# A change to a kernel

A Trainium2 kernel in raw Bass. Each change is traced through the code before it is run; then its result is given, and at the end why.

## The inputs

From the reference program:

~~~python
D_MODEL = 1024
BATCH = 1
SEQ = 512
DEPTH = 1
DEC_BATCH = 1
DEC_SEQ = 64
PAST_LEN = 128
CHUNK = 64
D_MIX = D_MODEL
POOL_WIDTH = D_MIX // 2
POOL_WINDOWS = (2, 4, 8, 16)
POOL_GROUPS = len(POOL_WINDOWS)
POOL_GROUP = POOL_WIDTH // POOL_GROUPS
POOL_HIST = max(POOL_WINDOWS) - 1
GLA_HEADS = 4
GLA_DV = (D_MIX - POOL_WIDTH) // GLA_HEADS
GLA_DK = GLA_DV // 2
GATE_RANK = 16
GATE_NORMALIZER = 16.0
N_IN = POOL_WIDTH + 2 * GLA_HEADS * GLA_DK + 2 * GLA_HEADS * GLA_DV + GATE_RANK
SPLITS = (POOL_WIDTH,
          POOL_WIDTH + GLA_HEADS * GLA_DK,
          POOL_WIDTH + 2 * GLA_HEADS * GLA_DK,
          POOL_WIDTH + 2 * GLA_HEADS * GLA_DK + GLA_HEADS * GLA_DV,
          POOL_WIDTH + 2 * GLA_HEADS * GLA_DK + 2 * GLA_HEADS * GLA_DV)
NUM_EXPERTS = 32
TOP_K = 4
EXPERT_FF = D_MODEL
SWIGLU_LIMIT = 7.0
SWIGLU_ALPHA = 1.702
MOE_BLOCK = 128
LN_EPS = 1e-5
RMS_EPS = 1e-6
kernel_name = "hybrid_pool_gla_moe_stream_step"
_drawn_inputs = setup_inputs
def setup_inputs(seed: int = 0) -> dict:
    key = jax.random.key(seed)
    ks = jax.random.split(key, 24)
    beta = (8.0 * DEPTH) ** -0.25
    nrm = lambda kk, shape, s: jax.random.normal(kk, shape, jnp.float32) * s
    return {
        "x_prompt": nrm(ks[0], (BATCH, SEQ, D_MODEL), 1.0),
        "x_sample": nrm(ks[1], (DEC_BATCH, DEC_SEQ, D_MODEL), 1.0),
        "state_pool": nrm(ks[2], (DEPTH, DEC_BATCH, POOL_HIST, POOL_WIDTH), 1.0),
        "state_gla": nrm(ks[3], (DEPTH, DEC_BATCH, GLA_HEADS, GLA_DK, GLA_DV), 1.0),
        "w_in": nrm(ks[4], (DEPTH, D_MODEL, N_IN), D_MODEL ** -0.5),
        "w_pool": nrm(ks[5], (DEPTH, POOL_GROUPS, POOL_GROUP, POOL_GROUP), POOL_GROUP ** -0.5),
        "pool_scale": 1.0 + nrm(ks[6], (DEPTH, POOL_WIDTH), 0.02),
        "w_gate_up": nrm(ks[7], (DEPTH, GATE_RANK, GLA_HEADS * GLA_DK), GATE_RANK ** -0.5),
        "b_gate": nrm(ks[8], (DEPTH, GLA_HEADS * GLA_DK), 0.01),
        "gla_norm_w": 1.0 + nrm(ks[9], (DEPTH, GLA_DV), 0.02),
        "w_out": nrm(ks[10], (DEPTH, D_MIX, D_MODEL), beta * D_MIX ** -0.5),
        "ln1_g": 1.0 + nrm(ks[11], (DEPTH, D_MODEL), 0.02),
        "ln1_b": nrm(ks[12], (DEPTH, D_MODEL), 0.01),
        "w_router": nrm(ks[13], (DEPTH, D_MODEL, NUM_EXPERTS), D_MODEL ** -0.5),
        "b_router": nrm(ks[14], (DEPTH, NUM_EXPERTS), 0.01),
        "w_gu": nrm(ks[15], (DEPTH, NUM_EXPERTS, D_MODEL, 2 * EXPERT_FF), D_MODEL ** -0.5),
        "b_gu": nrm(ks[16], (DEPTH, NUM_EXPERTS, 2 * EXPERT_FF), 0.01),
        "w_down": nrm(ks[17], (DEPTH, NUM_EXPERTS, EXPERT_FF, D_MODEL), beta * EXPERT_FF ** -0.5),
        "b_down": nrm(ks[18], (DEPTH, NUM_EXPERTS, D_MODEL), 0.01),
        "ln2_g": 1.0 + nrm(ks[19], (DEPTH, D_MODEL), 0.02),
        "ln2_b": nrm(ks[20], (DEPTH, D_MODEL), 0.01),
    }
def setup_inputs(seed=0):
    import zlib
    import numpy as np
    out = dict(_drawn_inputs(seed))
    spreads = {}
    factors = {'pool_scale': 2.768,
     'b_gate': 7.911,
     'b_router': 2.938,
     'b_gu': 8.0,
     'b_down': 8.0,
     'ln2_g': 2.834,
     'ln2_b': 5.898}
    for name, (base, spread) in spreads.items():
        noise = np.random.default_rng([zlib.crc32(name.encode()), seed]).standard_normal(out[name].shape)
        drawn = base * np.exp(spread * noise) if base else spread * noise
        out[name] = __import__('jax').numpy.asarray(drawn.astype(out[name].dtype))
    for name, factor in factors.items():
        out[name] = (out[name] * factor).astype(out[name].dtype)
    return out
~~~

## The kernel

This version passes the check below. Parts that the changes do not touch are left out, as marked.

~~~python
import concourse.bass as bass
from concourse import mybir
from contextlib import ExitStack
F32 = mybir.dt.float32
I32 = mybir.dt.int32
U32 = mybir.dt.uint32
F16 = mybir.dt.float16
ALU = mybir.AluOpType
ACT = mybir.ActivationFunctionType
AX = mybir.AxisListType
P = 128
D = 1024
KT = D // P
PROMPT, SAMPLE = 512, 64
TOK = PROMPT + SAMPLE
TILES = 5
ROWS = [P, P, P, P, SAMPLE]
CHUNK = 64
NCH = TOK // CHUNK
HEADS, DK, DV = 4, 64, 128
HIST = 15
GROUPS = 4
RANK = 16
SEG_S = 16 + PROMPT
EXTW = SEG_S + 16 + SAMPLE
# ... lines 26 to 30 left out
SLOT = 4096
RING = 8
PER = 6
UNROLL = 4
ALPHA = 2.0 ** 0.25
LN_EPS, RMS_EPS = 1e-5, 1e-6
GATE_NORM = 16.0
LIMIT, SWISH = 7.0, 1.702
W_UP, X_UP = 1024.0, 256.0
ROW_BUFS = 4
BUFS = 8
DOWN = 1.0 / (W_UP * X_UP)
CLAMP = 80.0 * GATE_NORM
def build(nc, x_prompt, x_sample, state_pool, state_gla, w_in, w_pool, pool_scale, w_gate_up,
# ... lines 45 to 47 left out
    with ExitStack() as ctx:
        def sem(name):
            return ctx.enter_context(nc.semaphore(name))
        ring = ctx.enter_context(nc.sbuf_tensor("ring", [P, RING * SLOT], F32))
        work = ctx.enter_context(nc.sbuf_tensor("work", [P, 20408], F32))
        bank = [ctx.enter_context(nc.psum_tensor(f"bank{i}", [P, 512], F32)) for i in range(4)]
        wide = [ctx.enter_context(nc.psum_tensor(f"wide{i}", [P, 1024], F32)) for i in range(2)]
        banks = bank + [wide[0][:, 0:512], wide[0][:, 512:1024], wide[1][:, 0:512],
# ... lines 56 to 58 left out
        def slot(s, a, b):
            return ring[:, s * SLOT:(s + 1) * SLOT].rearrange("p (a b) -> p a b", a=a)
        cursor = [0]
        def take(n, at=None):
            if at is None:
                at = cursor[0]
                cursor[0] += n
                assert cursor[0] <= 20408, cursor[0]
            return work[:, at:at + n]
# ... lines 68 to 72 left out
        wr_sb = take(KT * E).rearrange("p (k e) -> p k e", e=E)
# ... lines 74 to 82 left out
        A = cursor[0]
        xh, xl = [take(KT * TOK // 2).bitcast(F16).rearrange("p (k t) -> p k t", k=KT) for _ in range(2)]
        ext = take(GROUPS * EXTW).rearrange("p (g t) -> p g t", g=GROUPS)
        qk_at = cursor[0]
        qk = take(4 * TOK).rearrange("p (m t) -> p m t", m=4)
        dec_at = cursor[0]
        G = take(2 * TOK).rearrange("p (m t) -> p m t", m=2)
        B = take(2 * TOK).rearrange("p (m t) -> p m t", m=2)
        X = take(2 * TOK).rearrange("p (m t) -> p m t", m=2)
        r_at = cursor[0]
        r = take(TILES * 512).rearrange("p (t e) -> p t e", t=TILES)
        wglr = take(KT * RANK).rearrange("p (k r) -> p k r", k=KT)
        glr_hl = [take(KT * RANK // 2).bitcast(F16).rearrange("p (k r) -> p k r", k=KT) for _ in range(2)]
        auxT = take(8)
        wp_sb = take(GROUPS * P).rearrange("p (g d) -> p g d", g=GROUPS)
        causal = take(CHUNK)[0:CHUNK, :]
        rcnt = take(GROUPS * 16).rearrange("p (g t) -> p g t", g=GROUPS)
# ... lines 100 to 105 stand in the diff
        tail7 = 6 * SLOT + 5120
        glrT = ring[0:RANK, tail7:tail7 + TOK]
        wgu16 = ring[0:RANK, tail7 + TOK:tail7 + TOK + 256]
        aux = ring[0:7, tail7 + 1920:tail7 + 1920 + P]
        hist = ring[0:HIST, tail7 + 832:tail7 + 832 + 512]
        keep = ring[:, tail7 + 1344:tail7 + 1344 + TOK]
        S_samp = ring[0:DK, 6 * SLOT + 7680:8 * SLOT].rearrange("p (h e) -> p h e", h=HEADS)
        v64 = ring[0:CHUNK, 8192:8192 + NCH * 512].rearrange("p (c e) -> p c e", c=NCH)
        kbln = ring[0:CHUNK, 12800:15104].rearrange("p (c n) -> p c n", c=NCH)
# ... lines 115 to 132 stand in the diff
        bgu_nat = take(2 * FF, r_at)[0:E, :]
        cursor[0] = A + 2304
        g1 = take(4 * BLK).rearrange("p (c s) -> p c s", c=4)
        u1 = take(4 * BLK).rearrange("p (c s) -> p c s", c=4)
        sg = take(4 * BLK).rearrange("p (c s) -> p c s", c=4)
        hm = take(KT * BLK).rearrange("p (k s) -> p k s", k=KT)
        assert cursor[0] <= A + KT * TOK
        cursor[0] = A + KT * TOK
# ... lines 141 to 147 left out
        xg = take(D)[0:BLK, :]
        def half_words(n, a):
            return take(n).bitcast(F16).rearrange("p (a b) -> p a b", a=a)
        xhi = [half_words(KT * BLK // 2, KT) for _ in range(2)]
        xlo = [half_words(KT * BLK // 2, KT) for _ in range(2)]
        split_w = [half_words(KT * P // 2, KT) for _ in range(2)]
        assert cursor[0] <= dec_at
        cursor[0] = dec_at
        split_w += [half_words(KT * P // 2, KT) for _ in range(2 * BUFS - 2)]
        whi, wlo = split_w[:BUFS], split_w[BUFS:]
        orow = take(D)[0:BLK, :]
        cur = take(2)
        cur_i = take(2).bitcast(I32)
        before = take(E * (MAXB - 1))
# ... lines 162 to 170 stand in the diff
        slot_in = [sem(f"slot_in{s}") for s in range(RING)]
        split_done, down_read = sem("split_done"), sem("down_read")
        made = sem("made")
# ... lines 174 to 179 left out
        mid_diff, mid_exp = sem("mid_diff"), sem("mid_exp")
        qd_done = sem("qd_done")
        b_exp = sem("b_exp")
# ... lines 183 to 196 stand in the diff
        h_done, h_stored = sem("h_done"), sem("h_stored")
        hT_ready, hT_out = sem("hT_ready"), sem("hT_out")
        logit_ready, top_done, top_exp = sem("logit_ready"), sem("top_done"), sem("top_exp")
        routed, ranked = sem("routed"), sem("ranked")
        pos_ready = sem("pos_ready")
        bgu_ready, bgu_out = sem("bgu_ready"), sem("bgu_out")
# ... lines 203 to 222 left out
        def parts(p):
            at = PIECES[p][3] * SLOT
            return [ring[:, at + i * SLOT // 2:at + (i + 1) * SLOT // 2].bitcast(F16)
                    .rearrange("p (k n) -> p k n", k=KT) for i in range(2)]
# ... lines 227 to 229 left out
        units += [("v", t, t * P, ROWS[t]) for t in range(TILES)]
        units += [("u", m, a, n) for m in range(4) for a, n in ((0, 512), (512, 64))]
        units += [("r", t, t * P, ROWS[t]) for t in range(TILES)]
        END = {k: max(i for i, u in enumerate(units) if u[0] == k) + 1 for k in ("glr", "qk", "gk", "u", "v", "r")}
        CH_ORDER = [0, 8, 1, 2, 3, 4, 5, 6, 7]
        U, R = END["v"], END["u"]
        MIXED = [("kbl", f) for f in range(5)] + [("unit", U), ("unit", U + 1), ("score", 0), ("score", 1)]
        MIXED += [("unit", U + 2), ("unit", U + 3), ("score", 2), ("score", 3), ("score", 4)]
        MIXED += [("unit", U + 4), ("unit", U + 5), ("chunk", 0), ("chunk", 1), ("unit", U + 6), ("unit", U + 7)]
        MIXED += [("chunk", 2), ("unit", R), ("hist", 0)]
# ... lines 240 to 247 stand in the diff
            return banks[2 + i % 2]
        def hold(eng, s, value):
            eng.wait_ge(s, value)
# ... lines 251 to 253 left out
            def step(ins):
                ins.then_inc(s, 1)
                n[0] += 1
                eng.wait_ge(s, n[0])
            return step
        block = ctx.enter_context(nc.Block())
# ... lines 260 to 266 stand in the diff
            return b * 16 + 16 * (EARLIER[i] + 1 + 3 * TURNS)
        def unit_done(n, u):
            return n * 16 + (u + 1 + BUFS)
# ... lines 270 to 278 left out
        def _(sp):
            for t in range(TILES):
                src = x_prompt[0, t * P:(t + 1) * P, :] if t < 4 else x_sample[0]
                sp.dma_start(xn[0:ROWS[t], t, :], src).then_inc(x_in[t], 16)
# ... lines 283 to 295 left out
            for p, (_, c, s, _) in enumerate(PIECES):
                for dst, src, done in loads[:N_SMALL] if p == 2 else loads[N_SMALL:] if p == 3 else []:
                    sp.dma_start(dst, src).then_inc(done, 16)
                sp.dma_start(slot(s, 8, 512), w_in[0, :, c:c + 512].rearrange("(k p) n -> p k n", p=P))\
                  .then_inc(slot_in[s], 16)
            for s in range(2):
                if s == 0:
                    sp.wait_ge(pooled, GROUPS)
                else:
                    sp.wait_ge(proj_ready, END["r"])
                sp.dma_start(slot(4 + s, 4, 1024), w_out[0, 512 * s:512 * s + 512, :]
                             .rearrange("(k p) n -> p k n", p=P)).then_inc(slot_in[4 + s], 16)
            sp.wait_ge(gates_done, 1)
            sp.dma_start(lng, ln1_g[0].partition_broadcast(P)).then_inc(ln_in, 16)
            sp.dma_start(lnb, ln1_b[0].partition_broadcast(P)).then_inc(ln_in, 16)
            def load(e, i, s):
                if i < 4:
                    c = (i % 2) * FF + (i // 2) * 512
                    src = w_gu[0, bass.ds(e, 1), :, c:c + 512].rearrange("a (k p) n -> p (a k) n", p=P)
                    sp.dma_start(slot(s, 8, 512), src).then_inc(slot_in[s], 16)
                else:
                    src = w_down[0, bass.ds(e, 1), (i - 4) * 512:(i - 3) * 512, :]\
                        .rearrange("a (k p) n -> p (a k) n", p=P)
# ... lines 319 to 325 stand in the diff
                    for i in range(PER):
                        if i < 2:
                            hold(sp, down_read, e * 2 + (i + 1))
                        else:
                            hold(sp, split_done, e * 16 + 4 * (i - 1))
                        load(e, i, piece_slot(j, i))
            sp.wait_ge(cnt_done, 1)
            more = sp.value_load(n_over_i[0:1, 0:1], min_val=0, max_val=E)
            with sp.If(more > 0):
                with sp.Fori(0, more) as b:
                    hold(sp, down_read, down_done(b + (E - 1)))
                    hold(sp, ov_known, b + 1)
                    e = sp.value_load(cur_i[0:1, 0:1], min_val=0, max_val=E - 1)
                    for i in range(PER):
                        load(e, i, i)
                hold(sp, down_read, down_done(more + (E - 1)))
            sp.wait_ge(down_read, down_done(E - 2))
            sp.dma_start(g2n, ln2_g[0].partition_broadcast(P)).then_inc(ln2_in, 16)
            sp.dma_start(b2n, ln2_b[0].partition_broadcast(P)).then_inc(ln2_in, 16)
            sp.wait_ge(layer_end, 5)
            for t in range(TILES):
                sp.dma_start(yt[0:ROWS[t], t, :], acc_dram[t * P:t * P + ROWS[t], :]).then_inc(x_in[t], 16)
            for t in range(TILES):
                sp.wait_ge(y_done, t + 1)
                dst = y_prompt[0, t * P:(t + 1) * P, :] if t < 4 else y_sample[0]
                sp.dma_start(dst, yt[0:ROWS[t], t, :]).then_inc(y_stored, 16)
            sp.wait_ge(y_stored, 16 * TILES)
            sp.wait_ge(states_out, 16 * 4)
        @block.gpsimd
        def _(pool):
# ... lines 356 to 383 left out
            pool.memset(ext[:, :, 0:16], 0.0).then_inc(made, 1)
            pool.memset(ext[:, :, SEG_S:SEG_S + 1], 0.0).then_inc(made, 1)
# ... lines 386 to 389 left out
            for g in range(GROUPS):
                u = ext[:, g, :]
                src, dst, other = u, pool_a, pool_b
                for k in range(g + 1):
                    d = 1 << k
                    lo = 2 * d - 1
# ... lines 396 to 399 left out
                pool.tensor_tensor(u[:, 16:], dst[:, 16:], u[:, 16:], ALU.subtract).then_inc(pooled, 1)
                pool.wait_ge(pooled, g + 1)
# ... lines 402 to 409 left out
            pool.wait_ge(s_done, NCH)
# ... lines 411 to 439 left out
            def scatter(n, p):
                pool.wait_ge(out_ready, n + 2)
                hold(pool, scattered, n * 16 + 32)
                pool.indirect_dma_start(acc_dram, bass.IndirectOffsetOnAxis(ap=dst_i[p], axis=0),
                                        orow, None, bounds_check=TOK + BLK - 1,
                                        compute_op=ALU.add).then_inc(scattered, 16)
# ... lines 446 to 467 left out
        def _(act):
# ... lines 469 to 501 left out
            def split_hi(j):
                p, b = j // 4, j % 4
                src = slot(PIECES[p][2], 8, 512)
                act.wait_ge(slot_in[PIECES[p][2]], 16)
                if p >= 2:
                    act.wait_ge(win_lo, 4 * (p - 1))
                act.activation(parts(p)[0][:, :, b * P:(b + 1) * P], src[:, :, b * P:(b + 1) * P], ACT.Copy,
                               scale=W_UP).then_inc(win_hi, 1)
            for t in range(TILES):
                n = ROWS[t]
                for b in range(2):
                    act.wait_ge(xT_filled, 2 * t + b + 1)
                    act.activation(xh[:, 4 * b:4 * b + 4, t * P:t * P + n], banks[b][:, 0:4 * P]
                                   .rearrange("p (k t) -> p k t", k=4)[:, :, 0:n], ACT.Copy, scale=X_UP)\
# ... lines 516 to 518 left out
            for i in range(END["gk"]):
                if i == 4:
                    act.wait_ge(small_in, 16 * N_SMALL)
                    act.activation(glr_hl[0], wglr, ACT.Copy, scale=W_UP).then_inc(glr_hi, 1)
# ... lines 523 to 532 left out
            act.activation(G, X, ACT.Exp, scale=1.0 / GATE_NORM).then_inc(act_order, 1)
            act.wait_ge(act_order, 2)
            act.activation(X, X, ACT.Exp, scale=-1.0 / GATE_NORM).then_inc(mid_exp, 1)
            evac(END["gk"] + 2)
            act.wait_ge(qd_done, 1)
            act.activation(G, B, ACT.Exp, scale=1.0 / GATE_NORM).then_inc(b_exp, 1)
            act.wait_ge(last_diff, 1)
            act.activation(X, X, ACT.Exp, scale=-1.0 / GATE_NORM).then_inc(last_exp, 1)
            for i in range(END["gk"] + 3, END["v"]):
                evac(i)
            def evac_kbl(f):
                act.wait_ge(kbl_T, f + 1)
                act.wait_ge(proj_ready, END["v"])
                c0, nc_ = 2 * f, min(2, NCH - 2 * f)
                act.activation(kbln[:, c0:c0 + nc_, :], banks[f % 2][0:CHUNK, 0:256 * nc_]
# ... lines 548 to 556 stand in the diff
                base = CHUNK * (c % 2)
                act.activation(o_nat[base:base + CHUNK, c // 2, :], banks[4 + i % 2][0:CHUNK, :], ACT.Copy)\
                   .then_inc(o_out, 1)
            for what, i in MIXED:
                if what == "kbl":
                    evac_kbl(i)
                elif what == "unit":
                    evac(i)
                elif what == "chunk":
# ... lines 566 to 577 stand in the diff
                n = ROWS[t]
                if t >= 2:
                    act.wait_ge(logit_ready, t - 1)
                for b in range(2):
                    act.wait_ge(hT_ready, 2 * t + b + 1)
                    act.activation(hT[t % 2][:, 4 * b:4 * b + 4, 0:n], banks[b][:, 0:4 * P]
                                   .rearrange("p (m t) -> p m t", m=4)[:, :, 0:n], ACT.Copy).then_inc(hT_out, 1)
            for t in range(TILES):
                n = ROWS[t]
                act.wait_ge(h_done, t + 1)
                act.dma_start(h_dram[t * P:t * P + n, :], xn[0:n, t, :]).then_inc(h_stored, 16)
                act.dma_start(acc_dram[t * P:t * P + n, :], xn[0:n, t, :]).then_inc(acc_in, 16)
                evac_hT(t)
                act.wait_ge(top_done, t + 1)
# ... lines 592 to 597 stand in the diff
                               .rearrange("p (c e) -> p e c", c=4), ACT.Copy).then_inc(bgu_out, 1)
            act.wait_ge(bgu_out, 4)
            act.nop().then_inc(layer_end, 1)
            act.wait_ge(layer_end, 4)
            def rows_hi(m, q):
                for b in range(2):
                    act.wait_ge(gT_ready, m * 2 + (b + 1))
                    act.activation(xhi[q][:, 4 * b:4 * b + 4, :], bank[b][:, 0:4 * BLK]
                                   .rearrange("p (k s) -> p k s", k=4), ACT.Copy, scale=X_UP).then_inc(gT_hi, 1)
            def hi(n, u, s, got):
                if u % 4 == 0:
                    act.wait_ge(slot_in[s], got)
                act.wait_ge(unit_used, unit_done(n, u) - BUFS)
                c = (u % 4) * P
                act.activation(whi[u % BUFS], slot(s, 8, 512)[:, :, c:c + P], ACT.Copy, scale=W_UP)\
                   .then_inc(hi_done, 1)
            def swish(n, half):
                act.wait_ge(gate_min, n * 2 + (half + 1))
                act.wait_ge(hm_done, n * 2 + (half + 2))
                act.activation(sg, g1, ACT.Sigmoid, scale=SWISH).then_inc(sig_done, 1)
            def weigh(n, p):
                act.wait_ge(down_read, down_done(n))
                act.wait_ge(scattered, n * 16 + 32)
                act.activation(orow, wide[1][0:BLK, :], ACT.Copy, scale=slots[p][:, 0:1])\
                   .then_inc(out_ready, 1)
            def act_block(it, n, j, left):
                for u in range(BUFS, 16):
                    if u == 14:
                        swish(n, 0)
                    hi(n, u, piece_slot(j, u // 4), landed(it, j, u // 4))
                swish(n, 1)
                if left > 0:
                    rows_hi(n + 1, (j + 1) % 2)
                    j1 = (j + 1) % UNROLL
                    for u in range(BUFS):
                        hi(n + 1, u, piece_slot(j1, u // 4), landed(it + (j + 1) // UNROLL, j1, u // 4))
# ... lines 634 to 650 left out
        def _(pe):
            def mm(out, w, x, start, stop):
                return pe.matmul(out, w, x, start=start, stop=stop, skip_group_check=True)
# ... lines 654 to 696 left out
            for i in range(END["v"]):
                if i == END["qk"]:
# ... lines 699 to 702 left out
                    pe.transpose(banks[0][:, 32:39], aux, ident[0:7, 0:7]).then_inc(xT_filled, 1)
# ... lines 704 to 707 left out
            def kbl_tokens(f):
# ... lines 709 to 714 left out
                last.then_inc(kbl_T, 1)
            def scores(f):
# ... lines 717 to 723 left out
                last.then_inc(att_ready, 1)
# ... lines 725 to 732 left out
            def z_product(i):
# ... lines 734 to 737 left out
                pe.wait_ge(pooled, g + 1)
                if i >= 2:
                    pe.wait_ge(z_out, i - 1)
                a, n = ((16, 512), (SEG_S + 16, 64))[i % 2]
                mm(z_bank(i)[:, 0:n], wp_sb[:, g, :], ext[:, g, a:a + n], True, True).then_inc(z_ready, 1)
            def chunk(i):
# ... lines 744 to 749 left out
                for h in range(HEADS):
                    last = mm(banks[i % 2][0:DK, h * DV:(h + 1) * DV], kbln[:, c, h * DK:(h + 1) * DK],
# ... lines 752 to 759 left out
                for h in range(HEADS):
                    o = banks[4 + i % 2][0:CHUNK, h * DV:(h + 1) * DV]
                    mm(o, attT[:, c, h, :], v64[:, c, h * DV:(h + 1) * DV], True, False)
                    last = mm(o, qb[:, h, c * CHUNK:(c + 1) * CHUNK], S[:, h, :], False, True)
                last.then_inc(o_ready, 1)
            for what, i in MIXED:
                if what == "kbl":
                    kbl_tokens(i)
                elif what == "unit":
                    unit_out(i)
                elif what == "score":
                    scores(i)
                elif what == "chunk":
                    chunk(i)
                elif what == "hist":
                    history()
                elif what == "z":
# ... lines 777 to 791 stand in the diff
            pe.wait_ge(o_out, NCH)
            pe.wait_ge(proj_out, END["r"])
            pe.wait_ge(s_done, NCH)
            mix(0, 0)
            mix(1, 0)
            for t in range(TILES):
                n = ROWS[t]
                pe.wait_ge(o_norm, t + 1)
                if t >= 2:
                    pe.wait_ge(oT_out, t - 1)
                for m in range(4):
                    last = pe.transpose(banks[t % 2][:, m * P:m * P + n], o_nat[0:n, t, m * P:(m + 1) * P],
# ... lines 804 to 809 stand in the diff
                n = ROWS[t]
                pe.wait_ge(h_done, t + 1)
                for b in range(2):
                    pe.wait_ge(hT_out, 2 * t - 1 + b) if t else pe.wait_ge(oT_out, TILES)
                    for k in range(4):
                        last = pe.transpose(banks[b][:, k * P:k * P + n],
# ... lines 816 to 820 left out
                for k in range(KT):
                    last = mm(banks[2][0:n, 0:E], hT[t % 2][:, k, 0:n], wr_sb[:, k, :], k == 0, k == KT - 1)
                last.then_inc(logit_ready, 1)
            def positions(t):
                n = ROWS[t]
# ... lines 826 to 828 left out
                for s in range(t):
                    mm(banks[3][0:n, 0:E], ones[:, 0:n], member[:, s, :], s == 0, False)
                mm(banks[3][0:n, 0:E], tri[0:n, 0:n], member[0:n, t, :], t == 0, True).then_inc(pos_ready, 1)
# ... lines 832 to 841 left out
            pe.wait_ge(mix_ready, TILES)
            pe.wait_ge(h_stored, 16 * TILES)
            pe.wait_ge(acc_in, 16 * TILES)
# ... lines 845 to 851 stand in the diff
                    pe.wait_ge(bgu_out, f - 1)
                for c in range(4):
                    last = pe.transpose(banks[f % 2][:, c * E:(c + 1) * E],
# ... lines 855 to 859 left out
            def table(m, e):
# ... lines 861 to 865 left out
                for t in range(TILES):
                    n = ROWS[t]
                    last = mm(bank[0][0:BLK, 480:483], hot[0:n, t, :], info[0:n, t, bass.ds(e, 1), :],
# ... lines 869 to 879 left out
            gate_bank = [bank[2], wide[0][:, 0:512]]
            up_bank = [bank[3], wide[0][:, 512:1024]]
            def unit(n, u, q):
                half, which = u // 8, (u // 4) % 2
# ... lines 884 to 886 left out
                if u % 4 == 0:
                    pe.wait_ge(free, n * 2 + (half + 1))
                pe.wait_ge(split_done, n * 16 + (u + 17))
                o = out[half][:, (u % 4) * BLK:(u % 4 + 1) * BLK]
                for k in range(KT):
                    mm(o, whi[u % BUFS][:, k, :], xhi[q][:, k, :], k == 0, False)
                    mm(o, whi[u % BUFS][:, k, :], xlo[q][:, k, :], False, False)
                    last = mm(o, wlo[u % BUFS][:, k, :], xhi[q][:, k, :], False, k == KT - 1)
                last.then_inc(unit_used, 1)
            def down(n, s, got):
                pe.wait_ge(out_ready, n + 1)
                pe.wait_ge(hm_done, n * 2 + 3)
                for c in range(2):
                    mm(wide[1][0:BLK, c * 512:(c + 1) * 512], chosen,
                       bd_sb[:, c * 512:(c + 1) * 512], True, False)
                for k in range(KT):
                    if k % 4 == 0:
                        pe.wait_ge(hm_done, n * 2 + (k // 4 + 3))
                        pe.wait_ge(slot_in[s[k // 4]], got[k // 4])
                    w = slot(s[k // 4], 4, 1024)
                    for c in range(2):
                        last = mm(wide[1][0:BLK, c * 512:(c + 1) * 512], hm[:, k, :],
                                  w[:, k % 4, c * 512:(c + 1) * 512], False, k == KT - 1)
# ... lines 910 to 922 left out
            for t in range(TILES):
                n = ROWS[t]
                last = mm(banks[3][:, 256:256 + E], ones[0:n, :], member[0:n, t, :], t == 0, t == TILES - 1)
            last.then_inc(cnt_ready, 1)
# ... lines 927 to 932 stand in the diff
            more = pe.value_load(n_over_i[0:1, 0:1], min_val=0, max_val=E)
            with pe.If(more > 0):
                with pe.Fori(0, more) as b:
# ... lines 936 to 943 left out
        def _(dve):
# ... lines 945 to 947 left out
            for t in range(TILES):
                n = ROWS[t]
                for b in range(2):
                    dve.wait_ge(xT_hi, 2 * t + b + 1)
                    dve.scalar_tensor_tensor(xl[:, 4 * b:4 * b + 4, t * P:t * P + n], banks[b][:, 0:4 * P]
                                             .rearrange("p (k t) -> p k t", k=4)[:, :, 0:n], X_UP,
                                             xh[:, 4 * b:4 * b + 4, t * P:t * P + n], ALU.mult, ALU.subtract)\
                       .then_inc(xT_out, 1)
            def split_lo(j):
                p, c = j // 4, slice(j % 4 * P, (j % 4 + 1) * P)
                hi, lo = parts(p)
                dve.wait_ge(win_hi, j + 1)
                dve.scalar_tensor_tensor(lo[:, :, c], slot(PIECES[p][2], 8, 512)[:, :, c], W_UP, hi[:, :, c],
                                         ALU.mult, ALU.subtract).then_inc(win_lo, 1)
            for j in range(8):
                split_lo(j)
            dve.wait_ge(glr_hi, 1)
            dve.scalar_tensor_tensor(glr_hl[1], wglr, W_UP, glr_hl[0], ALU.mult, ALU.subtract).then_inc(glr_lo, 1)
# ... lines 966 to 972 stand in the diff
                split_lo(j)
            dve.wait_ge(proj_out, END["gk"])
            dve.scalar_tensor_tensor(X, G, -1.0, G, ALU.mult, ALU.min).then_inc(gate_abs, 1)
            dve.wait_ge(gate_ln, 1)
            step(dve.scalar_tensor_tensor(G, G, 0.0, X, ALU.min, ALU.subtract))
            for m in range(2):
                step(dve.tensor_tensor_scan(B[:, m, :], keep, G[:, m, :], 0.0, ALU.mult, ALU.add))
# ... lines 980 to 982 left out
            mid = B3[:, :, CHUNK // 2 - 1:CHUNK // 2].to_broadcast([P, 2 * NCH, CHUNK])
            end = B3[:, :, CHUNK - 1:CHUNK].to_broadcast([P, 2 * NCH, CHUNK])
            step(dve.tensor_tensor(X3, B3, mid, ALU.subtract))
            dve.tensor_scalar(X, X, CLAMP, -CLAMP, ALU.min, ALU.max).then_inc(mid_diff, 1)
            dve.wait_ge(mid_exp, 1)
            for half in range(2):
                hp = slice(64 * half, 64 * half + 64)
                step(dve.tensor_tensor(kd[:, half::2, :], qk[hp, 2:4, :], X[hp, :, :], ALU.mult))
            qd_m = qd.rearrange("p c h t -> p h c t")
            q4 = qk[:, 0:2, :].rearrange("p m (c t) -> p m c t", t=CHUNK)
            for half in range(2):
                hp = slice(64 * half, 64 * half + 64)
                for m in range(2):
                    step(dve.scalar_tensor_tensor(qd_m[:, 2 * m + half], q4[hp, m], DK ** -0.5, G4[hp, m],
                                                  ALU.mult, ALU.mult))
            dve.nop().then_inc(qd_done, 1)
            dve.tensor_tensor(X3, B3, end, ALU.subtract).then_inc(last_diff, 1)
            dve.wait_ge(last_exp, 1)
            step(dve.tensor_tensor(kblT, qk[:, 2:4, :], X, ALU.mult))
            dve.wait_ge(b_exp, 1)
            for half in range(2):
                hp = slice(64 * half, 64 * half + 64)
                step(dve.scalar_tensor_tensor(qb[:, half::2, :], qk[hp, 0:2, :], DK ** -0.5, G[hp, :, :],
                                              ALU.mult, ALU.mult))
                step(dve.tensor_copy(decay[:, half::2, :], G4[hp, :, :, CHUNK - 1]))
# ... lines 1008 to 1010 left out
            def mask(f):
                c0, k = 2 * f, min(2, NCH - 2 * f)
                dve.wait_ge(att_ready, f + 1)
                dst = attT[:, c0:c0 + k, :, :].rearrange("p c h i -> p (c h) i")
                src = banks[2 + f % 2][0:CHUNK, 0:256 * k].rearrange("p (a i) -> p a i", i=CHUNK)
                step(dve.tensor_scalar(dst, src, 3e38, -3e38, ALU.min, ALU.max))
                dve.tensor_tensor(dst, dst, causal.unsqueeze(1).to_broadcast([CHUNK, 4 * k, CHUNK]),
                                  ALU.mult).then_inc(att_out, 1)
            def history():
                dve.wait_ge(state_T, 1)
                for st in range(2):
                    step(dve.tensor_copy(state_rows[:, st, :], banks[2 + st][0:HIST, :]))
                dve.nop().then_inc(state_rows_out, 1)
            def silu(t):
                n = ROWS[t]
                dve.wait_ge(proj_out, END["u"] + t + 1)
                step(dve.tensor_tensor(r[0:n, t, :], r[0:n, t, :], sig[0:n, t, :], ALU.mult))
                if t == TILES - 1:
                    dve.nop().then_inc(gates_done, 1)
            def state(i, c):
                S_old, S_new = (S_in, S_samp) if c == 8 else (S_pp[c % 2], S_pp[(c + 1) % 2])
                dve.wait_ge(su_ready, i + 1)
                if i >= 1:
                    dve.wait_ge(o_ready, i)
                for h in range(HEADS):
                    last = dve.scalar_tensor_tensor(S_new[:, h, :], S_old[:, h, :], decay[:, h, c:c + 1],
                                                    banks[i % 2][0:DK, h * DV:(h + 1) * DV], ALU.mult, ALU.add)
                last.then_inc(s_done, 1)
                dve.wait_ge(s_done, i + 1)
            def norm(t):
                n = ROWS[t]
# ... lines 1042 to 1048 stand in the diff
                                  ALU.mult, ALU.add).then_inc(ms_ready, 1)
                step(dve.tensor_tensor(o, o, r[0:n, t, :], ALU.mult))
# ... lines 1051 to 1059 stand in the diff
                    history()
                elif what == "gate":
# ... lines 1062 to 1067 stand in the diff
                    step(dve.bn_stats(small[0:n, 24 + 6 * c:30 + 6 * c], v[:, 512 * c:512 * c + 512]))
                step(dve.bn_aggr(mean, small[0:n, 24:36]))
                dve.tensor_scalar(small[0:n, 48 + t:49 + t], mean[:, 1:2], eps, None, ALU.add)\
                   .then_inc(var_ready, 1)
            def normalize(v, n, t, g, b, turn):
                step(dve.scalar_tensor_tensor(v, v, small[0:n, 40 + 2 * (t % 2):41 + 2 * (t % 2)], g[0:n, :],
                                              ALU.subtract, ALU.mult))
                dve.wait_ge(std_ready, turn + t + 1)
                return dve.scalar_tensor_tensor(v, v, small[0:n, 48 + t:49 + t], b[0:n, :], ALU.mult, ALU.add)
            def route(t):
                n = ROWS[t]
# ... lines 1079 to 1082 left out
                step(dve.tensor_tensor(lg, banks[2][0:n, 0:E], br_sb[0:n, :], ALU.add))
                step(dve.max(top, lg))
                step(dve.tensor_scalar(small[0:n, 8:9], top[:, 0:1], -1.0, None, ALU.mult))
# ... lines 1086 to 1092 left out
                step(dve.tensor_scalar(g4, g4, small[0:n, 21:22], 1.0 / ALPHA, ALU.mult, ALU.mult))
                for k in range(TOPK):
# ... lines 1095 to 1097 left out
                    else:
                        step(dve.tensor_tensor(mem, mem, hot_k, ALU.add))
                    step(dve.scalar_tensor_tensor(gate, hot_k, g4[:, k:k + 1], gate, ALU.mult, ALU.add))
                dve.nop().then_inc(routed, 1)
            def rank_tile(t):
                n = ROWS[t]
                dve.wait_ge(pos_ready, t + 1)
                step(dve.scalar_tensor_tensor(rank[0:n, t, 0:E], banks[3][0:n, 0:E], 1.0, member[0:n, t, :],
                                              ALU.add, ALU.mult))
                dve.nop().then_inc(ranked, 1)
            dve.wait_ge(ln_in, 32)
            for t in range(TILES):
# ... lines 1110 to 1119 stand in the diff
                if t >= 2:
                    rank_tile(t - 2)
            route(TILES - 1)
            rank_tile(TILES - 2)
# ... lines 1124 to 1132 left out
            def counts():
                dve.wait_ge(cnt_ready, 1)
                step(dve.tensor_copy(count, banks[3][:, 256:256 + E]))
                for j in range(MAXB - 1):
                    step(dve.tensor_scalar(over[:, :, j], count, float(BLK * (j + 1)), None, ALU.is_gt))
                step(dve.tensor_reduce(n_over[:, 0:1], over.rearrange("p e j -> p (e j)"), AX.X, ALU.add))
                dve.tensor_copy(n_over_i[:, 0:1], n_over[:, 0:1]).then_inc(cnt_done, 1)
                dve.wait_ge(cnt_done, 1)
            def onehot(m, e, first=None):
                if not isinstance(m, int) or m > 0:
                    dve.wait_ge(table_ready, m)
                for t in range(TILES):
                    n = ROWS[t]
# ... lines 1146 to 1148 left out
                    else:
                        last = dve.tensor_scalar(hot[0:n, t, :], iota1[0:n, 0:BLK], first[0:n, :], place,
                                                 ALU.add, ALU.is_equal)
# ... lines 1152 to 1164 left out
            def act_half(n, half, e):
                dve.wait_ge(unit_used, unit_done(n, 8 * half + 3))
# ... lines 1167 to 1175 left out
                dve.wait_ge(gate_free, n * 2 + (half + 3))
                dve.tensor_scalar(g1, g1, LIMIT, None, ALU.min).then_inc(gate_min, 1)
                dve.wait_ge(unit_used, unit_done(n, 8 * half + 7))
                dve.scalar_tensor_tensor(u1, tile(ub), DOWN, bias(8 + 4 * half), ALU.mult, ALU.add)\
                   .then_inc(up_free, 1)
                dve.wait_ge(up_free, n * 2 + (half + 3))
                dve.tensor_scalar(u1, u1, LIMIT, -LIMIT, ALU.min, ALU.max).then_inc(up_clip, 1)
                dve.wait_ge(up_clip, n * 2 + (half + 1))
                dve.wait_ge(gate_min, n * 2 + (half + 1))
                dve.wait_ge(sig_done, n * 2 + (half + 1))
                dve.scalar_tensor_tensor(u1, u1, 1.0, g1, ALU.add, ALU.mult).then_inc(gate_up, 1)
                dve.wait_ge(gate_up, n * 2 + (half + 1))
# ... lines 1188 to 1190 left out
                dve.tensor_tensor(hm[:, 4 * half:4 * half + 4, :], u1, sg, ALU.mult).then_inc(hm_done, 1)
# ... lines 1192 to 1198 left out
            def lo(n, u, s):
# ... lines 1200 to 1202 left out
                dve.scalar_tensor_tensor(wlo[u % BUFS], slot(s, 8, 512)[:, :, c:c + P], W_UP, whi[u % BUFS],
                                         ALU.mult, ALU.subtract).then_inc(split_done, 1)
# ... lines 1205 to 1228 left out
            with dve.If(more > 0):
# ... lines 1230 to 1233 left out
                dve.tensor_tensor_scan(before, val_one, flat, 0.0, ALU.mult, ALU.add).then_inc(ov_setup, 1)
                dve.wait_ge(ov_setup, 2)
                dve.tensor_tensor(before, before, flat, ALU.mult).then_inc(ov_setup, 1)
# ... lines 1237 to 1255 left out
            for t in range(TILES + 1):
# ... lines 1257 to 1261 left out
                if t >= 1:
                    n = ROWS[t - 1]
                    normalize(yt[0:n, t - 1, :], n, t - 1, g2n, b2n, TILES).then_inc(y_done, 1)
# ... lines 1265 to 1284 left out
~~~

## The check

Each version is built for the chip and then run in the instruction-level simulator with its race detector on. The run must end, and the outputs must be finite and agree with the reference within bounds. A version can fail by a data race, a semaphore race, a deadlock, NaN or inf, wrong values, a read of memory that it has not written, or a refusal by the build. The simulator fills memory that was never written with NaN and refuses most reads of bytes that still belong to an earlier tile. The race detector takes semaphore waits and drains, with what follows from them, as order. Queue order serves between TensorE's matmuls and transposes, except in the row-tile case below; on another engine it does not order a compute instruction's write after an earlier compute instruction's read, whatever the distance. It also counts as data races, when nothing orders them, two engines on one PSUM bank and 32-partition quadrant, reads included; two matmuls from different row tiles of one tiling mode into one bank and quadrant; and two Pool instructions in which different Q7 cores both read or both write the same 16 partitions, the cores being counted from each operand's start partition. A wait on an engine's compute instruction covers its earlier compute instructions. Most reads of SBUF or PSUM bytes last written under another tensor's name are refused, padding included.

## Change 1, to the kernel above

~~~diff
--- before.py
+++ after.py
@@ -100,6 +100,8 @@
         S_in = take(HEADS * DV)[0:DK, :].rearrange("p (h e) -> p h e", h=HEADS)
         decay = take(HEADS * NCH)[0:DK, :].rearrange("p (h c) -> p h c", h=HEADS)
         stats = take(64)
+        spare = take(512)
+        sq_at = dec_at + TILES * 512
         state_rows = take(1024)[0:HIST, :].rearrange("p (s c) -> p s c", s=2)
         xn = ring[:, 6 * SLOT:6 * SLOT + TILES * D].rearrange("p (t d) -> p t d", t=TILES)
         o_nat = ring[:, 6 * SLOT + 5120:6 * SLOT + 7680].rearrange("p (t e) -> p t e", t=TILES)
@@ -115,18 +117,24 @@
         S_pp = [ring[0:DK, 15104 + 512 * i:15616 + 512 * i].rearrange("p (h e) -> p h e", h=HEADS)
                 for i in range(2)]
         kd = ring[0:DK, 0:2304].rearrange("p (h t) -> p h t", h=HEADS)
-        qd = ring[0:DK, 2304:4608].rearrange("p (c h t) -> p c h t", c=NCH, h=HEADS)
-        qb = ring[0:DK, 4608:6912].rearrange("p (h t) -> p h t", h=HEADS)
-        kblT = ring[:, 6912:8064].rearrange("p (m t) -> p m t", m=2)
+        qd = ring[0:DK, 3584:5888].rearrange("p (c h t) -> p c h t", c=NCH, h=HEADS)
+        qb = ring[0:DK, 5888:8192].rearrange("p (h t) -> p h t", h=HEADS)
+        kblT = ring[:, 2304:3456].rearrange("p (m t) -> p m t", m=2)
         pool_a = ring[:, 16384:16384 + EXTW]
         pool_b = ring[:, 16384 + EXTW:16384 + 2 * EXTW]
         attT = qd
+        wo_words = [ring[:, 512 * i:512 * i + 512] for i in range(7)] + [spare]
+        wo_words += [ring[:, 3584 + 512 * i:4096 + 512 * i] for i in range(8)]
+        wo_hi, wo_lo = [[w.bitcast(F16) for w in wo_words[i::2]] for i in range(2)]
+        zh, zl = [take(2 * TOK, A + i * 2 * TOK).bitcast(F16).rearrange("p (k t) -> p k t", k=4)
+                  for i in range(2)]
         bguT = take((E + 1) * 16, A + TOK).rearrange("p (e f) -> p e f", f=16)
         bd_sb = take(D, A + TOK + 528)[0:E, :]
         assert TOK + 528 + D <= 2304
         hT = [take(KT * P, A + 2304 + i * KT * P).rearrange("p (k t) -> p k t", k=KT)
               for i in range(2)]
-        oT = take(4 * TOK, qk_at).rearrange("p (m t) -> p m t", m=4)
+        oh, ol = [take(2 * TOK, qk_at + i * 2 * TOK).bitcast(F16).rearrange("p (m t) -> p m t", m=4)
+                  for i in range(2)]
         sig = take(TILES * 512, dec_at).rearrange("p (t e) -> p t e", t=TILES)
         lng = take(D, dec_at)
         lnb = take(D, dec_at + D)
@@ -162,9 +170,8 @@
         val_e = take(E * (MAXB - 1))
         val_b = take(E * (MAXB - 1))
         val_one = take(E * (MAXB - 1))
-        yt = ring[:, 0:TILES * D].rearrange("p (t d) -> p t d", t=TILES)
-        g2n = ring[:, TILES * D:(TILES + 1) * D]
-        b2n = ring[:, (TILES + 1) * D:(TILES + 2) * D]
+        yt = ring[:, 2 * SLOT:2 * SLOT + TILES * D].rearrange("p (t d) -> p t d", t=TILES)
+        g2n, b2n = [ring[:, 2 * SLOT + (TILES + i) * D:2 * SLOT + (TILES + i + 1) * D] for i in range(2)]
         assert (TILES + 2) * D <= 2 * SLOT
         x_in = [sem(f"x_in{t}") for t in range(TILES)]
         small_in, later_in = sem("small_in"), sem("later_in")
@@ -183,14 +190,16 @@
         last_diff, last_exp = sem("last_diff"), sem("last_exp")
         decayed = sem("decayed")
         state_T, state_rows_out = sem("state_T"), sem("state_rows_out")
-        pooled, z_ready, z_out = sem("pooled"), sem("z_ready"), sem("z_out")
+        pooled, z_ready, z_hi, z_out = sem("pooled"), sem("z_ready"), sem("z_hi"), sem("z_out")
+        wout_hi, wout_lo = sem("wout_hi"), sem("wout_lo")
         kbl_T, kbl_out = sem("kbl_T"), sem("kbl_out")
         att_ready, att_out = sem("att_ready"), sem("att_out")
         o_ready, o_out = sem("o_ready"), sem("o_out")
         su_ready, s_done = sem("su_ready"), sem("s_done")
         gates_done = sem("gates_done")
         ms_ready, rms_ready = sem("ms_ready"), sem("rms_ready")
-        o_norm, oT_ready, oT_out = sem("o_norm"), sem("oT_ready"), sem("oT_out")
+        o_norm, oT_ready = sem("o_norm"), sem("oT_ready")
+        oT_hi, oT_out = sem("oT_hi"), sem("oT_out")
         mix_ready, mix_used = sem("mix_ready"), sem("mix_used")
         var_ready, std_ready = sem("var_ready"), sem("std_ready")
         ln_in, late_in = sem("ln_in"), sem("late_in")
@@ -240,8 +249,9 @@
         for t in range(3):
             MIXED += [("chunk", 3 + t), ("gate", t), ("unit", R + 1 + t)]
         MIXED += [("chunk", 6), ("gate", 3), ("norm", 0), ("unit", R + 4), ("chunk", 7), ("gate", 4), ("norm", 1)]
-        MIXED += [("z", i) for i in range(4)] + [("chunk", 8)] + [("z", i) for i in range(4, 8)]
-        MIXED += [("norm", t) for t in range(2, TILES)]
+        MIXED += [("z", i) for i in range(4)] + [("w_out", 0), ("w_out", 1), ("chunk", 8)]
+        MIXED += [("z", i) for i in range(4, 8)] + [("w_out", 2), ("w_out", 3), ("norm", 2), ("norm", 3)]
+        MIXED += [("w_out", 4), ("w_out", 5), ("norm", 4), ("w_out", 6), ("w_out", 7)]
         def unit_bank(i):
             return banks[2 + i % 6] if i < END["v"] else banks[6 + i % 2]
         def z_bank(i):
@@ -260,7 +270,7 @@
         TURNS = E // UNROLL
         EARLIER = [1, 1, 0, 0, 2, 2, 0, 0]
         def piece_slot(j, i):
-            return (j * PER + i) % RING
+            return (j * PER + i + 2) % RING
         def landed(it, j, i):
             return it * 48 + 16 * (EARLIER[piece_slot(j, i)] + (j * PER + i) // RING + 1)
         def landed_again(b, i):
@@ -319,7 +329,6 @@
                     sp.dma_start(slot(s, 4, 1024), src).then_inc(slot_in[s], 16)
             sp.wait_ge(o_norm, TILES)
             sp.dma_start(bgu_nat, b_gu[0]).then_inc(late_in, 16)
-            sp.dma_start(bd_sb, b_down[0]).then_inc(late_in, 16)
             with sp.Fori(0, TURNS) as it:
                 for j in range(UNROLL):
                     e = it * UNROLL + j
@@ -548,9 +557,18 @@
                                .rearrange("p (c n) -> p c n", n=256), ACT.Copy).then_inc(kbl_out, 1)
             def evac_z(i):
                 g, (a, n) = i // 2, ((0, 512), (512, 64))[i % 2]
-                act.wait_ge(z_ready, i + 1 if i % 2 else i + 2)
-                act.activation(ext[:, g, a:a + n], z_bank(i)[:, 0:n], ACT.Copy,
-                               scale=auxT[:, 2 + g:3 + g]).then_inc(z_out, 1)
+                act.wait_ge(z_ready, i + 1)
+                act.activation(zh[:, g, a:a + n], z_bank(i)[:, 0:n], ACT.Copy,
+                               scale=auxT[:, 2 + g:3 + g]).then_inc(z_hi, 1)
+            def w_out_hi(k):
+                act.wait_ge(slot_in[4 + k // 4], 32)
+                if k < 4:
+                    act.wait_ge(att_ready, 5)
+                    act.wait_ge(kbl_T, 5)
+                else:
+                    act.wait_ge(o_ready, NCH)
+                act.activation(wo_hi[k], slot(4 + k // 4, 4, 1024)[:, k % 4, :], ACT.Copy, scale=W_UP)\
+                   .then_inc(wout_hi, 1)
             def evac_o(i):
                 c = CH_ORDER[i]
                 act.wait_ge(o_ready, i + 1)
@@ -566,12 +584,14 @@
                     evac_o(i)
                 elif what == "z":
                     evac_z(i)
+                elif what == "w_out":
+                    w_out_hi(i)
             def evac_oT(t):
                 n = ROWS[t]
                 act.wait_ge(oT_ready, t + 1)
-                act.activation(oT[:, :, t * P:t * P + n], banks[t % 2][:, 0:4 * P]
+                act.activation(oh[:, :, t * P:t * P + n], banks[t % 2][:, 0:4 * P]
                                .rearrange("p (m t) -> p m t", m=4)[:, :, 0:n], ACT.Copy,
-                               scale=auxT[:, 6:7]).then_inc(oT_out, 1)
+                               scale=auxT[:, 6:7]).then_inc(oT_hi, 1)
             for t in range(TILES):
                 evac_oT(t)
             def evac_hT(t):
@@ -592,6 +612,8 @@
                 n = ROWS[t]
                 act.activation(small[0:n, 16:20], small[0:n, 0:4], ACT.Exp, bias=small[0:n, 8:9],
                                accum_out=small[0:n, 20:21]).then_inc(top_exp, 1)
+            act.wait_ge(mix_ready, TILES)
+            act.dma_start(bd_sb, b_down[0]).then_inc(late_in, 16)
             for f in range(4):
                 act.wait_ge(bgu_ready, f + 1)
                 act.activation(bguT[:, 0:E, 4 * f:4 * f + 4], banks[f % 2][:, 0:4 * E]
@@ -777,15 +799,16 @@
                     z_product(i)
             def mix(t, half):
                 n = ROWS[t]
-                pe.wait_ge(slot_in[4 + half], 32)
                 if half == 1:
                     pe.wait_ge(oT_out, t + 1)
+                hi, lo = [x[:, :, t * P:t * P + n] for x in ((zh, zl), (oh, ol))[half]]
                 for k in range(4 * half, 4 * half + 4):
-                    w = ext[:, k, t * P:t * P + n] if k < 4 else oT[:, k - 4, t * P:t * P + n]
+                    pe.wait_ge(wout_lo, k + 1)
                     for c in range(2):
-                        last = mm(wide[t % 2][0:n, c * 512:(c + 1) * 512], w,
-                                  slot(4 + half, 4, 1024)[:, k % 4, c * 512:(c + 1) * 512],
-                                  k == 0, k == KT - 1)
+                        o, cs = wide[t % 2][0:n, c * 512:(c + 1) * 512], slice(c * 512, (c + 1) * 512)
+                        mm(o, hi[:, k % 4, :], wo_hi[k][:, cs], k == 0, False)
+                        mm(o, hi[:, k % 4, :], wo_lo[k][:, cs], False, False)
+                        last = mm(o, lo[:, k % 4, :], wo_hi[k][:, cs], False, k == KT - 1)
                 if half == 1:
                     last.then_inc(mix_ready, 1)
             pe.wait_ge(z_out, 8)
@@ -804,6 +827,7 @@
                                         ident[0:n, 0:n])
                 last.then_inc(oT_ready, 1)
             pe.wait_ge(states_out, 64)
+            pe.wait_ge(wout_lo, KT)
             pe.nop().then_inc(down_read, 2)
             pe.nop().then_inc(split_done, 8)
             def hT_and_logits(t):
@@ -845,7 +869,7 @@
             pe.wait_ge(scattered, 32)
             pe.nop().then_inc(split_done, 8)
             positions(TILES - 2)
-            pe.wait_ge(late_in, 16 * 2)
+            pe.wait_ge(late_in, 16)
             pe.wait_ge(hT_out, 2 * TILES)
             for f in range(4):
                 if f >= 2:
@@ -927,6 +951,7 @@
             table(1, 1)
             pe.wait_ge(cnt_done, 1)
             rows(0, 0, 16, 2)
+            pe.wait_ge(late_in, 16 * 2)
             pe.nop().then_inc(down_read, 2)
             experts(pe, pe_block)
             pe.wait_ge(cnt_done, 1)
@@ -966,7 +991,8 @@
             for j in range(8, 14):
                 split_lo(j)
             dve.wait_ge(xT_filled, 11)
-            step(dve.tensor_copy(auxT[:, 0:7], banks[0][:, 32:39]))
+            step(dve.tensor_copy(auxT[:, 0:2], banks[0][:, 32:34]))
+            step(dve.tensor_scalar(auxT[:, 2:7], banks[0][:, 34:39], X_UP, None, ALU.mult))
             dve.tensor_copy(ext[:, :, SEG_S + 1:SEG_S + 16], banks[0][:, 0:4 * P]
                             .rearrange("p (k t) -> p k t", k=4)[:, :, 0:HIST]).then_inc(xT_out, 1)
             for j in range(14, 16):
@@ -1042,7 +1068,7 @@
                 dve.wait_ge(o_out, {0: 3, 1: 5, 2: 7, 3: 9, 4: 9}[t])
                 o = o_nat[0:n, t, :]
                 o3 = o.rearrange("p (h e) -> p h e", h=HEADS)
-                sq = ring[0:n, 0:512]
+                sq = work[0:n, sq_at:sq_at + 512]
                 step(dve.tensor_tensor(sq, o, o, ALU.mult))
                 step(dve.tensor_reduce(stats[0:n, 32:36], sq.rearrange("p (h e) -> p h e", h=HEADS), AX.X, ALU.add))
                 dve.tensor_scalar(stats[0:n, 4 * t:4 * t + 4], stats[0:n, 32:36], 1.0 / DV, RMS_EPS,
@@ -1051,9 +1077,22 @@
                 dve.wait_ge(rms_ready, t + 1)
                 dve.tensor_tensor(o3, o3, stats[0:n, 4 * t:4 * t + 4].unsqueeze(2).to_broadcast([n, HEADS, DV]),
                                   ALU.mult).then_inc(o_norm, 1)
+            def z_lo(i):
+                g, (a, n) = i // 2, ((0, 512), (512, 64))[i % 2]
+                dve.wait_ge(z_hi, i + 1)
+                dve.scalar_tensor_tensor(zl[:, g, a:a + n], z_bank(i)[:, 0:n], auxT[:, 2 + g:3 + g],
+                                         zh[:, g, a:a + n], ALU.mult, ALU.subtract).then_inc(z_out, 1)
+            def w_out_lo(k):
+                dve.wait_ge(wout_hi, k + 1)
+                dve.scalar_tensor_tensor(wo_lo[k], slot(4 + k // 4, 4, 1024)[:, k % 4, :], W_UP, wo_hi[k],
+                                         ALU.mult, ALU.subtract).then_inc(wout_lo, 1)
             for what, i in MIXED:
                 if what == "score":
                     mask(i)
+                elif what == "z":
+                    z_lo(i)
+                elif what == "w_out":
+                    w_out_lo(i)
                 elif what == "chunk":
                     state(i, CH_ORDER[i])
                 elif what == "hist":
@@ -1062,6 +1101,12 @@
                     silu(i)
                 elif what == "norm":
                     norm(i)
+            for t in range(TILES):
+                n = ROWS[t]
+                dve.wait_ge(oT_hi, t + 1)
+                dve.scalar_tensor_tensor(ol[:, :, t * P:t * P + n], banks[t % 2][:, 0:4 * P]
+                                         .rearrange("p (m t) -> p m t", m=4)[:, :, 0:n], auxT[:, 6:7],
+                                         oh[:, :, t * P:t * P + n], ALU.mult, ALU.subtract).then_inc(oT_out, 1)
             def moments(v, n, t, eps):
                 mean = small[0:n, 40 + 2 * (t % 2):42 + 2 * (t % 2)]
                 for c in range(2):
@@ -1110,10 +1155,10 @@
                 n = ROWS[t]
                 dve.wait_ge(mix_ready, t + 1)
                 v = xn[0:n, t, :]
-                dve.scalar_tensor_tensor(v, v, ALPHA, wide[t % 2][0:n, :], ALU.mult, ALU.add)\
+                dve.scalar_tensor_tensor(v, v, ALPHA / DOWN, wide[t % 2][0:n, :], ALU.mult, ALU.add)\
                    .then_inc(mix_used, 1)
                 dve.wait_ge(mix_used, t + 1)
-                moments(v, n, t, LN_EPS)
+                moments(v, n, t, LN_EPS / DOWN ** 2)
                 normalize(v, n, t, lng, lnb, 0).then_inc(h_done, 1)
                 if t >= 1:
                     route(t - 1)
~~~

### Trace

1. The diff, in order.
   - Layout: `spare` takes 512 words and `sq_at` is `dec_at + 2560`.
   - Ring: `qd` moves to 3584:5888, `qb` to 5888:8192, `kblT` to 2304:3456.
   - New names: `wo_words`, `wo_hi`, `wo_lo`, and `zh`, `zl` at A. `oh`, `ol` replace `oT`.
   - `yt`, `g2n`, `b2n` move to slots 2 and 3.
   - Semaphores `z_hi`, `wout_hi`, `wout_lo`, `oT_hi` are added.
   - `MIXED` gains eight `w_out` entries.
   - `piece_slot` shifts by 2.
   - SP: the `bd_sb` load leaves SP.
   - ACT: `evac_z`, `w_out_hi`, `evac_oT` change, and `bd_sb` is loaded after `mix_ready`.
   - PE: `mix` uses three fp16 products, the nop gets a `wout_lo` wait, and `late_in` is waited at 16 and then 32.
   - DVE: `auxT` is scaled, `sq` moves, and `z_lo`, `w_out_lo` and the `ol` loop are new. Layer norm works at scale 1/DOWN.

2. Ring moves. `kd` 0:2304, `kblT` 2304:3456, `qd` 3584:5888 and `qb` 5888:8192 are disjoint and stay in slots 0 and 1, and `v64` begins at 8192. The words 0 to 6 cover 0:3584, and words 8 to 15 cover 3584:7680. Does `w_out_hi(0)` overwrite a live `kd`? It waits `att_ready` 5 and `kbl_T` 5, the last score and the last token transpose, so `kd` and `kblT` are dead. For k=4 it waits `o_ready` at `NCH`, so `attT` and `qb` are dead. `wo_lo[3]` is `spare`, and DVE waits `wout_hi` k+1 before each low write. Closed.

3. `sq` at dec_at+2560:3072 lies in X (2304:3456), past `sig` (0:2560). X's last read is the stepped `kblT` product on DVE, after `last_exp`. DVE then writes `sq` itself, so the bytes are ordered. The `work` total depends on A, whose takes are partly left out, so the sum cannot be formed.

4. `zh` is A:A+1152 and `zl` is A+1152:A+2304, both over `xh`. Can a projection still read `xh`? In `MIXED` the last unit R+4 precedes z 0 on PE, and `evac_z` waits `z_ready` i+1, which covers the earlier matmuls. Old readers are gone. `bguT` (from A+576) and `bd_sb` (A+1104:2128) overlap them later. `bd_sb` is now issued after `mix_ready` at TILES, when the last mix has read both.

5. z banks: `z_bank` alternates banks 2 and 3. ACT reads bank 2 for i=0, DVE reads it after `z_hi` 1, and PE rewrites it for i=2 only after `z_out` 1. For i=7 it waits `z_out` 6, which covers i=5 in the same bank. The same scheme holds for banks 0 and 1 with `oT_hi` and `oT_out`: t=2 waits `oT_out` 1, and t=4 waits 3. No two engines meet in a bank.

6. Deadlock in the new `MIXED`? Both ACT and DVE follow z 0..3, w_out 0,1, chunk 8, z 4..7, w_out 2,3, norms 2,3, w_out 4,5, norm 4, w_out 6,7. `w_out_hi(4)` needs `slot_in[5]` at 32, whose load needs only `proj_ready` at `END["r"]`. PE has issued chunk 8 by then. Nothing circular appears.

7. Scale. `auxT[:, 2:7]` carries 256 for `pool_scale` and the GLA weight, and `wo_hi` carries 1024, so the product carries 262144 = 1/DOWN. The residual uses `ALPHA / DOWN` and eps uses `LN_EPS / DOWN ** 2`, so the normalized value is unchanged. Weights near 19 and activations in the thousands fit fp16. The first product of k=0 has start true, one per bank, which matches the Trainium skill's PSUM page on the first matmul of a group.

8. Slots. Piece q=j*6+i goes to slot (q+2)%8, once per eight pieces, so q//8 still counts loads. For e=0, pieces 0,1 go to slots 2,3 after `down_read`, raised once `states_out` 64 and `wout_lo` 8 hold. Pieces 2,3 go to slots 4,5 on `split_done` 4 and 8, behind the same waits. Pieces 4,5 go to 6,7 on 12 and 16, after `h_stored` and `acc_in`. For e=1, pieces 0,1 go to 0,1 on `down_read` 3 and 4, after every mix. The last pieces of a turn, q=22 and 23, go to slots 0 and 1, and the next turn's q=0 to slot 2. After the final turn `yt`, `g2n` and `b2n` occupy slots 2 and 3, so those loads should be checked against the last pieces. q=16 and 17 (j=2, i=4 and 5) are the last in slots 2 and 3. They are the down pieces of expert E-2, which `down_done(E - 2)` covers. Closed.

9. `late_in`. SP now issues
   `sp.dma_start(bgu_nat, b_gu[0]).then_inc(late_in, 16)`
   after `o_norm` at TILES. ACT issues
   `act.dma_start(bd_sb, b_down[0]).then_inc(late_in, 16)`
   after `mix_ready` at TILES. PE then has `pe.wait_ge(late_in, 16)` before the `bgu_nat` transposes. Is the `bd_sb` transfer held until the first has landed, or until that PE wait has passed? ACT's waits before it are `top_done`, `h_done`, `hT_ready` and `mix_ready`. `mix_ready` follows `oT_out` and `wout_lo`, and the printed chain contains no `late_in`. `bgu_ready` comes only after ACT's issue. SP waits for nothing on `late_in` either.

10. Values: both transfers may be in flight together, each adding up to 16. The sum 16 can be reached by `bd_sb` alone, or by a mix of both, with `bgu_nat` not landed. The Trainium skill's DMA page warns of this: with two DMAs in flight on one semaphore, one's early engine completions fill the other's count. It gives no order between DMAs of different issuers. Before the change PE waited for 32, the full total, which only both could reach. PE's other waits there (`mix_ready`, `h_stored`, `acc_in`, `scattered`, `hT_out`) do not concern the `bgu_nat` transfer.

11. The later wait of 32 before the first `down` is the full total and protects `bd_sb`. It does nothing for the transposes already run. The unordered read of `bgu_nat` would follow as a data race, but its root is a threshold that different increments can meet.

12. Weighing: ring reuse, banks, scaling and slot rotation close on printed waits. The one open fault is the wait at 16, with two unordered increments of 16. It is structural on every schedule, though the bytes are usually in time. The forecast is a semaphore race on `late_in`, with the data race on `bgu_nat` as its consequence.

Verdict before the run: it fails with a semaphore race (chance of passing: 12 in 100).

### Result

The version failed with a semaphore race.

~~~text
SemaphoreRace: Activation (I-1054) increments semaphore 167:late_in from 16 to 32 and is not ordered after PE (I-3290)'s wait for it >= 16, which can be met by SP (I-79) (incremented it to 16) and also by this update: on hardware the wait may pass after either.
~~~

## Trying a fix

Steps 9 and 10 found it: ACT's `bd_sb` increment (I-1054) of semaphore 167, `late_in`, from 16 to 32 is unordered against PE's wait (I-3290) for 16, meant for SP's I-79. ACT must first wait for 16 itself; PE's wait for 32 stays valid.

~~~diff
--- before.py
+++ after.py
@@ -614,4 +614,5 @@
                                accum_out=small[0:n, 20:21]).then_inc(top_exp, 1)
             act.wait_ge(mix_ready, TILES)
+            act.wait_ge(late_in, 16)
             act.dma_start(bd_sb, b_down[0]).then_inc(late_in, 16)
             for f in range(4):
~~~

At ACT's new wait only SP's increment can make 16, so `bd_sb` adds its 16 after the counted increment and PE's 16 means `bgu_nat` landed. No cycle arises: SP issues that load after `o_norm`, which needs nothing that ACT does after this wait. No space or semaphore is added. The remaining risk is a second fault hidden in the ring moves or left-out lines; the printed waits make that unlikely. Chance of passing: 84 in 100.

The patched version passed the check.

The pass confirms that ACT's wait removes the semaphore race and shows no second fault; the patched version was not run on a chip. The patch cures the fault: the bytes of `bgu_nat` have landed before `bd_sb` can add to the count. It gives up the overlap of these two loads, and ACT, waiting in its queue, also waits for SP's load before it goes on.

## Why change 1 failed

A wait for at least a count is safe from an uncounted increment that comes after the wait, or after the increments that the wait counted. The message shows neither order, and the DMA page of the Trainium skill warns of two in-flight DMAs that share a semaphore. Before the change, PE waited for the full total of both, which neither load reaches alone.

On a chip the wait could pass with `bgu_nat` not landed and PE would read stale bytes. The simulated run had SP's increment first, and harm on a chip is not run.

The trace in hindsight. The forecast was right, and by the real cause: steps 9 and 10 decided it. The data race on `bgu_nat` that step 12 adds as a consequence was not reported. Step 6 is loose where it says that the load into `slot_in[5]` "needs only `proj_ready`", since SP waits `pooled` earlier in its queue; that closes no cycle. Step 9's list of ACT's waits is not complete, since the printed code also has ACT wait `oT_ready` and `logit_ready` before the load; neither orders the load after `late_in`. The pass of the patched version settles the doubts on ring reuse, banks and scale for the simulator. Step 3 left the total of `work` open because of left-out takes; the build accepted it.

To carry over. When a wait takes less than the full total of the increments that share its semaphore, check that each increment it does not count is ordered after the wait or after the increments that it counts, whichever engines issue them.
